# A change to a kernel

A Trainium2 kernel in Tile. Each change is traced through the code before it is run; then its result is given, and at the end why.

## The inputs

From the reference program:

~~~python
D_MODEL = 1024
BATCH = 1
SEQ = 512
DEPTH = 1
MEM_LEN = 256
CONV_CH = 512
CONV_GROUPS = 8
CONV_WIDTH = 3
MOBA_HEADS = 8
MOBA_HEAD_DIM = 64
MOBA_WIDTH = MOBA_HEADS * MOBA_HEAD_DIM
MOBA_BLOCK = 256
MOBA_TOPK = 3
MOBA_QCHUNK = 16
MEM_HEADS = 4
MEM_HEAD_DIM = 128
MEM_WIDTH = MEM_HEADS * MEM_HEAD_DIM
N_BRANCH = 3
IN_SPLITS = [CONV_CH, CONV_CH, CONV_CH, MOBA_WIDTH, MOBA_WIDTH, MOBA_WIDTH, MEM_WIDTH,
             D_MODEL, D_MODEL, D_MODEL]
IN_COLS = sum(IN_SPLITS)
D_FF = 2816
FFN_CONV_WIDTH = 3
EPS = 1e-6
kernel_name = "hybrid_gated_conv_moba_memxattn_block"
_drawn_inputs = setup_inputs
def setup_inputs(seed: int = 0) -> dict:
    key = jax.random.key(seed)
    ks = jax.random.split(key, 24)
    nrm = lambda k, shape, scale: jax.random.normal(k, shape, jnp.float32) * scale
    D = D_MODEL
    return {
        "x": nrm(ks[0], (BATCH, SEQ, D), 1.0),
        "mem": nrm(ks[1], (BATCH, MEM_LEN, D), 1.0),
        "g_mix": 1.0 + nrm(ks[2], (D,), 0.02),
        "w_in": nrm(ks[3], (D, IN_COLS), D ** -0.5),
        "b_gate": nrm(ks[4], (N_BRANCH * D,), 0.02),
        "conv_w": nrm(ks[5], (CONV_WIDTH, CONV_CH), CONV_WIDTH ** -0.5),
        "conv_b": nrm(ks[6], (CONV_CH,), 0.02),
        "moba_q_gain": 1.0 + nrm(ks[7], (MOBA_HEAD_DIM,), 0.02),
        "moba_k_gain": 1.0 + nrm(ks[8], (MOBA_HEAD_DIM,), 0.02),
        "g_mem": 1.0 + nrm(ks[9], (D,), 0.02),
        "w_mem_kv": nrm(ks[10], (D, 2 * MEM_WIDTH), D ** -0.5),
        "memq_gain": 1.0 + nrm(ks[11], (MEM_HEAD_DIM,), 0.02),
        "memk_gain": 1.0 + nrm(ks[12], (MEM_HEAD_DIM,), 0.02),
        "w_br_conv": nrm(ks[13], (CONV_CH, D), CONV_CH ** -0.5),
        "w_br_moba": nrm(ks[14], (MOBA_WIDTH, D), MOBA_WIDTH ** -0.5),
        "w_br_mem": nrm(ks[15], (MEM_WIDTH, D), MEM_WIDTH ** -0.5),
        "w_o": nrm(ks[16], (D, D), D ** -0.5),
        "g_ffn": 1.0 + nrm(ks[17], (D,), 0.02),
        "w_up": nrm(ks[18], (D, 2 * D_FF), D ** -0.5),
        "ffn_conv_w": nrm(ks[19], (FFN_CONV_WIDTH, D_FF), FFN_CONV_WIDTH ** -0.5),
        "ffn_conv_b": nrm(ks[20], (D_FF,), 0.02),
        "w_down": nrm(ks[21], (D_FF, D), D_FF ** -0.5),
    }
def setup_inputs(seed=0):
    import zlib
    import numpy as np
    out = dict(_drawn_inputs(seed))
    spreads = {}
    factors = {'g_mix': 2.931,
     'b_gate': 8.0,
     'conv_b': 21.052,
     'moba_q_gain': 25.127,
     'moba_k_gain': 30.624,
     'g_mem': 8.0,
     'memq_gain': 8.0,
     'memk_gain': 8.0,
     'g_ffn': 14.063,
     'ffn_conv_b': 19.57}
    for name, (base, spread) in spreads.items():
        noise = np.random.default_rng([zlib.crc32(name.encode()), seed]).standard_normal(out[name].shape)
        drawn = base * np.exp(spread * noise) if base else spread * noise
        out[name] = __import__('jax').numpy.asarray(drawn.astype(out[name].dtype))
    for name, factor in factors.items():
        out[name] = (out[name] * factor).astype(out[name].dtype)
    return out
~~~

## The kernel

This version passes the check below.

~~~python
from contextlib import ExitStack
import concourse.bass as bass
import concourse.bass_isa as bass_isa
import concourse.tile as tile
from concourse import mybir
from concourse._compat import with_exitstack
F32 = mybir.dt.float32
FR = mybir.dt.float32r
AF = mybir.ActivationFunctionType
ALU = mybir.AluOpType
RED = bass_isa.ReduceOp
AX = mybir.AxisListType
P = 128
S = 512
D = 1024
KD = D // P
ML = 256
NF = 22
EPS = 1e-6
NEG = -3.0e38
LOOK = 2
AHEAD = 5
NWARM = 16
FAST = frozenset(range(6, 21))
LEAD = 7
SPILL = (14, 15, 16, 17)
PLAN = """
x0 c0 c1 x1 c2 x2 q0 q1 x0 c0 c1 Q0 x1 c2 Q1 c3 x3 x4 q2 c4 x2 q1 c3 Q2 q3 x5 x6 c5 q4 x7 x3 Q3
x4 q2 c4 Q4 q3 x5 Q5 q5 q6 q7 x6 c5 Q6 q4 x7 q5 q6 q7 m0 m1 m2 m3 c6 m4 m5 m6 m7 R0 R0 m0 R0 R0
m1 R0 c7 m2 m3 c6 R0 R0 R0 R0 R0 m4 m5 m6 m7 c7 n0 n1 n2 n3 Q7 Q7 c8 c8 n4 n5 n6 n7 s0 s1 K0 K1
c9 c9 s2 s3 N0 c10 h0 N0 c10 N0 h0 N0 h0 N0 K2 c11 h1 c11 N0 h1 h1 K3 c12 h2 c12 N0 h2 N0 h2 N0
K0 K1 V0 V1 c13 h3 c13 h3 h3 V2 V3 K2 K3 c14 h4 c14 h4 h4 V4 V5 c15 h5 c15 h5 h5 V6 V7 N0 c16 h6
c16 h6 h6 C0 h7 h7 h7
"""
VEC = {}
_c = 0
for _n, _w in (
    ("g_mix", 8), ("g_mem", 8), ("g_ffn", 8), ("b_gate", 24),
    ("conv_w", 12), ("conv_b", 4),
    ("q_gain", 1), ("k_gain", 1), ("mq_gain", 1), ("mk_gain", 1),
    ("f_w", 66), ("f_b", 22),
):
    VEC[_n] = (_c, _w)
    _c += _w
NVEC = _c
T_B, T_C, T_X, T_Q, T_K, T_V, T_QM, T_G = 0, 4, 8, 12, 16, 20, 24, 28
def weight_units():
    u = []
    def inner(m, c, nk):
        u.extend((m, k, c) for k in range(nk))
    def outer(m, cs, nk):
        u.extend((m, k, c) for k in range(nk) for c in cs)
    outer("w_in", range(T_QM, T_QM + 4), KD)
    for c in range(4):
        inner("w_mem_kv", c, KD)
    outer("w_mem_kv", range(4, 8), KD)
    for c in range(4):
        for t in (T_C, T_X, T_B):
            inner("w_in", t + c, KD)
    for p in range(4):
        if p == 3:
            outer("w_in", range(T_V, T_V + 4), KD)
        inner("w_in", T_Q + p, KD)
        inner("w_in", T_K + p, KD)
    for g, m, ahead in ((0, "w_br_conv", 0), (2, "w_br_mem", 0), (1, "w_br_moba", AHEAD)):
        n = max(ahead, 1)
        for j in range(n):
            inner("w_in", T_G + 8 * g + j, KD)
        for j in range(8):
            inner(m, j, 4)
            if n + j < 8:
                inner("w_in", T_G + 8 * g + n + j, KD)
    outer("w_o", range(4), KD)
    for c in range(4, 8):
        inner("w_o", c, KD)
    outer("w_up", (0, NF, 1, NF + 1), KD)
    for f in range(2, NF):
        if f in FAST:
            for ks in (range(4), range(4, KD)):
                for c in (f, NF + f):
                    u.extend(("w_up", k, c) for k in ks)
        else:
            inner("w_up", f, KD)
            inner("w_up", NF + f, KD)
    outer("w_down", range(4), NF)
    for c in range(4, 8):
        inner("w_down", c, NF)
    return u
def piece_sizes(n):
    s = [2, 2, 4]
    while sum(s) < n:
        s.append(min(8, n - sum(s)))
    return s
@with_exitstack
def layer_kernel(ctx: ExitStack, tc: tile.TileContext, xT, memT, vecs, ws, outT):
    nc = tc.nc
    units = weight_units()
    sizes = piece_sizes(len(units))
    cp = ctx.enter_context(tc.tile_pool(name="cp", bufs=1))
    wp = ctx.enter_context(tc.tile_pool(name="wp", bufs=3))
    tp = ctx.enter_context(tc.tile_pool(name="tp", bufs=8))
    ps = ctx.enter_context(tc.tile_pool(name="ps", bufs=1, space=bass.MemoryType.PSUM))
    hp = ctx.enter_context(tc.tile_pool(name="hp", bufs=16))
    mp = ctx.enter_context(tc.tile_pool(name="mp", bufs=8))
    ctx.enter_context(tc.manual_schedule(engines={mybir.EngineType.PE}))
    mid = ctx.enter_context(ExitStack())
    cm = mid.enter_context(tc.tile_pool(name="cm", bufs=1))
    count = [0]
    def nm(s):
        count[0] += 1
        return f"{s}_{count[0]}"
    tmps = [0]
    def tmp(n=S, dt=F32):
        i = tmps[0]
        if i is not None:
            tmps[0] = (i + 1) % 10
            if i >= 8:
                return cm.tile([P, n], dt, tag="tmp", name=nm("tmp"), bufs=2)
        return tp.tile([P, n], dt, tag="tmp", name=nm("tmp"), bufs=8)
    PSB = {"acc": 4, "s": 2, "m": 2}
    def bank(tag="acc"):
        return ps.tile([P, 512], F32, tag=tag, name=nm(tag), bufs=PSB[tag])
    warm = cm.tile([P, ML], FR, name="warm")
    nc.vector.memset(warm.bitcast(F32), 0.0)
    vec = cp.tile([P, NVEC], F32, name="vec")
    nc.scalar.dma_start(vec, vecs)
    def V(name, i=0):
        c = VEC[name][0] + i
        return vec[:, c : c + 1]
    nc.scalar.preload_act_table_set("natural_log_exp_and_others")
    eps = cp.tile([P, 1], F32, name="eps")
    nc.vector.memset(eps, EPS)
    half_b = cp.tile([P, 24], F32, name="half_b")
    tasks = []
    clock = [0]
    def spawn(gen, delay=0):
        tasks.append([clock[0] + delay, gen])
    def advance():
        clock[0] += 1
        for t in list(tasks):
            if t[0] <= clock[0]:
                try:
                    t[0] = clock[0] + next(t[1])
                except StopIteration:
                    tasks.remove(t)
    st = {"u": 0, "left": 0, "off": 0, "loaded": 0, "dram": 0, "cut": 0, "use": 0, "n": 0, "look": 0}
    raws, cuts = {}, {}
    def load_piece():
        i = st["loaded"]
        if i >= len(sizes):
            return
        n = sizes[i]
        raw = wp.tile([P, 8 * P], F32, tag="raw", name=nm("raw"), bufs=3)
        d0 = st["dram"]
        nc.sync.dma_start(
            raw[:, : n * P], ws[d0 : d0 + n * P * P].rearrange("(p c) -> p c", p=P)
        )
        st["dram"] = d0 + n * P * P
        raws[i] = raw
        st["loaded"] = i + 1
    def cut_steps():
        i = st["cut"]
        if i >= len(sizes):
            return
        while st["loaded"] <= i:
            load_piece()
        m = sizes[i] * P
        raw = raws.pop(i)
        hi = wp.tile([P, 8 * P], FR, tag="hi", name=nm("hi"), bufs=3)
        lo = wp.tile([P, 8 * P], FR, tag="lo", name=nm("lo"), bufs=3)
        nc.scalar.activation(hi[:, :m], raw[:, :m], AF.Copy)
        st["cut"] = i + 1
        yield
        nc.vector.tensor_sub(lo[:, :m], raw[:, :m], hi[:, :m].bitcast(F32))
        cuts[i] = (hi, lo)
    def cut_piece():
        for _ in cut_steps():
            pass
    def take(want, n=1):
        for i in range(n):
            assert units[st["u"] + i] == want[i], (units[st["u"] + i], want[i])
        if st["left"] == 0:
            i = st["use"]
            st["use"] = i + 1
            while st["cut"] <= min(i + st["look"], len(sizes) - 1):
                cut_piece()
            while st["loaded"] < min(st["cut"] + 2, len(sizes)):
                load_piece()
            cuts.pop(i - 1, None)
            st["left"], st["off"] = sizes[i], 0
        assert st["left"] >= n
        hi, lo = cuts[st["use"] - 1]
        o = st["off"] * P
        st["off"] += n
        st["left"] -= n
        st["u"] += n
        return hi[:, o : o + n * P], lo[:, o : o + n * P]
    def passed(n):
        st["n"] += n
        while st["n"] >= 4:
            st["n"] -= 4
            advance()
    def mm3(out, l, r, start, stop):
        nc.tensor.matmul(out, l[0], r[0], start=start, stop=False)
        nc.tensor.matmul(out, l[1], r[0], start=False, stop=False)
        nc.tensor.matmul(out, l[0], r[1], start=False, stop=stop)
    def split_steps(dst, src, scale=None):
        hi, lo = dst
        if scale is None:
            nc.scalar.activation(hi, src, AF.Copy)
            yield
            nc.vector.tensor_sub(lo, src, hi.bitcast(F32))
        else:
            nc.scalar.activation(hi, src, AF.Copy, scale=scale)
            yield
            nc.vector.scalar_tensor_tensor(
                lo, src, scale, hi.bitcast(F32), op0=ALU.mult, op1=ALU.subtract
            )
    def split(dst, src, scale=None):
        for _ in split_steps(dst, src, scale):
            pass
    def proj_inner(mat, col, rhs, tag="acc"):
        out = bank(tag)
        nk = len(rhs)
        for k in range(nk):
            mm3(out, take([(mat, k, col)]), rhs[k], k == 0, k == nk - 1)
            if k < nk - 1:
                passed(1)
        return out
    def proj_outer(mat, cols, rhs, tags):
        outs = [bank(t) for t in tags]
        nk = len(rhs)
        for k in range(nk):
            for o, c in zip(outs, cols):
                mm3(o, take([(mat, k, c)]), rhs[k], k == 0, k == nk - 1)
            if k < nk - 1:
                passed(len(cols))
        return outs
    def small(n):
        return tp.tile([P, n], F32, tag=f"ty{n}", name=nm("ty"), bufs=6)
    def fold(dst, src, op):
        nc.vector.tensor_reduce(
            dst, src.rearrange("p (b i) -> p b i", i=32), axis=AX.X, op=op, apply_transpose=True
        )
    def spread(dst, src):
        n = src.shape[-1]
        nc.vector.transpose(
            dst.rearrange("p (b i) -> p b i", i=32),
            src.unsqueeze(2).to_broadcast([src.shape[0], n, 32]),
        )
    def join_steps(part, op, width=P, act=True):
        def shift(n):
            swap = small(part.shape[-1])
            for a in range(0, P, n):
                dst, src = swap[a : a + n, :], part[a ^ n : (a ^ n) + n, :]
                if act:
                    nc.scalar.activation(dst, src, AF.Copy)
                else:
                    nc.vector.tensor_copy(dst, src)
            return swap
        if width == P:
            swap = shift(64)
            yield
            nc.vector.tensor_tensor(part, part, swap, op=op)
            yield
        swap = shift(32)
        yield
        nc.vector.tensor_tensor(part, part, swap, op=op)
    def join(part, op, width=P):
        for _ in join_steps(part, op, width):
            pass
    def root_steps(w, v):
        s = small(v.shape[-1])
        nc.scalar.activation(s, v, AF.Ln, bias=eps)
        nc.scalar.activation(s, s, AF.Exp, scale=-0.5)
        yield
        nc.vector.scalar_tensor_tensor(w, v, EPS, s, op0=ALU.add, op1=ALU.mult)
        yield
        nc.vector.scalar_tensor_tensor(w, w, -0.5, s, op0=ALU.mult, op1=ALU.mult)
        yield
        nc.vector.scalar_tensor_tensor(w, w, 1.5, s, op0=ALU.add, op1=ALU.mult)
    def inv_root(v):
        w = small(v.shape[-1])
        for _ in root_steps(w, v):
            pass
        return w
    def row_steps(out, w, mean):
        part = small(mean.shape[-1] // 32)
        fold(part, mean, ALU.add)
        yield
        yield from join_steps(part, ALU.add, act=False)
        yield
        yield from root_steps(w, part)
        yield
        spread(out, w)
    def head_norm(q, gain, wait):
        n = q.shape[-1]
        sq = tmp()[:, :n]
        nc.scalar.activation(sq, q, AF.Square, scale=P ** -0.5)
        part = small(n // 32)
        fold(part, sq, ALU.add)
        join(part, ALU.add)
        r = inv_root(part)
        yield wait
        rows = tmp()[:, :n]
        spread(rows, r)
        nc.vector.scalar_tensor_tensor(q, q, gain, rows, op0=ALU.mult, op1=ALU.mult)
    yp = mid.enter_context(tc.tile_pool(name="yp", bufs=8))
    att = mid.enter_context(ExitStack())
    vp = att.enter_context(tc.tile_pool(name="vp", bufs=8))
    sp = att.enter_context(tc.tile_pool(name="sp", bufs=2))
    start = ExitStack()
    start.enter_context(
        tc.manual_schedule(
            engines={
                mybir.EngineType.DVE, mybir.EngineType.Activation, mybir.EngineType.SP
            }
        )
    )
    xr, mraw, xs = [], [], []
    def load_x(k):
        xr.append(mp.tile([P, S], F32, tag="mj", name=nm("xr")))
        nc.sync.dma_start(xr[k], xT[:, k, :])
    def load_mem(k):
        mr = vp.tile([P, 2, ML], F32, tag="v", name=nm("mr"))
        nc.sync.dma_start(mr, memT[:, k : k + 2, :])
        mraw.extend([mr[:, 0, :], mr[:, 1, :]])
    for step in "xwwxwxxwxxwxxmwmmm":
        if step == "x":
            load_x(len(xr))
        elif step == "w":
            load_piece()
        else:
            load_mem(len(mraw))
    ss_x = vp.tile([P, S], F32, tag="v", name="ss_x")
    rb = cm.tile([P, S], F32, name="rb")
    spots = [("st", 9)] * 8 + [("ph", 4)] * 3 + [("pl", 4)] * 3 + [("S", 2)] * 2
    spots = iter(spots)
    def spot():
        tag, n = next(spots)
        return sp.tile([P, 1280 if tag == "S" else S], FR, tag=tag, name=nm("xs"), bufs=n)[:, :S]
    junk = bank("s")
    for _ in range(NWARM):
        nc.tensor.matmul(junk[:, :ML], warm[:, :P], warm, start=True, stop=True)
    ss_m = sp.tile([P, ML], F32, tag="mb", name="ss_m", bufs=2)
    rmb = sp.tile([P, ML], F32, tag="mb", name="rmb", bufs=2)
    rmw = cp.tile([P, 8], F32, name="rmw")
    rmcol = cp.tile([P, 2], F32, name="rmcol")
    qacc = [bank("acc") for _ in range(4)]
    mh, hx, qm_n, kk, km, vm = ([] for _ in range(6))
    def x_split(k):
        xs.append((spot(), spot()))
        yield from split_steps(xs[k], xr[k], V("g_mix", k))
    def m_split(k):
        t = yp.tile([P, 2 * ML], FR, tag="yb", name=nm("mh"), bufs=8)
        mh.append((t[:, :ML], t[:, ML:]))
        yield from split_steps(mh[k], mraw[k], V("g_mem", k))
    def x_square(k):
        t = tmp() if k else ss_x
        nc.scalar.activation(t, xr[k], AF.Square, scale=D ** -0.5)
        yield
        if k:
            nc.vector.tensor_add(ss_x, ss_x, t)
    def m_square(k):
        t = tmp()[:, :ML] if k else ss_m
        nc.scalar.activation(t, mraw[k], AF.Square, scale=D ** -0.5)
        if k:
            nc.gpsimd.tensor_add(ss_m, ss_m, t)
        yield
    def q_scale(i):
        q = yp.tile([P, S], F32, tag="yr", name=nm("qmn"), bufs=7)
        nc.vector.tensor_mul(q, qacc[i], rb)
        qm_n.append(q)
        yield
    def h_steps(k):
        hl = tuple(hp.tile([P, S], FR, tag="h", name=nm("h")) for _ in range(2))
        nc.vector.scalar_tensor_tensor(
            xr[k], xr[k], V("g_mix", k), rb, op0=ALU.mult, op1=ALU.mult
        )
        yield
        hx.append(hl)
        yield from split_steps(hl, xr[k])
    def qm(k):
        for c in range(4):
            if k == KD - 1 and c == 2:
                yield
            mm3(qacc[c], take([("w_in", k, T_QM + c)]), xs[k], k == 0, k == KD - 1)
        yield
    def mem_k(c):
        acc = bank("s" if c < 2 else "acc")
        for k in range(KD):
            mm3(acc[:, :ML], take([("w_mem_kv", k, c)]), mh[k], k == 0, k == KD - 1)
        kk.append(tmp()[:, :ML])
        yield
        nc.scalar.activation(kk[c], acc[:, :ML], AF.Copy)
    vacc = []
    def mem_v(k):
        if k == 0:
            vacc.extend(bank("acc") for _ in range(2))
        w = take([("w_mem_kv", k, 4 + c) for c in range(4)], 4)
        for t in range(2):
            l = tuple(a[:, t * P : (t + 1) * P] for a in mh[k])
            mm3(vacc[t], l, w, k == 0, k == KD - 1)
        yield
    first = []
    def conv_c(i):
        first.append(proj_inner("w_in", T_C, xs))
        yield
    begin = {
        "x": x_split, "m": m_split, "q": x_square, "n": m_square, "h": h_steps,
        "c": lambda i: cut_steps(), "Q": qm, "K": mem_k, "V": mem_v, "C": conv_c, "s": q_scale,
        "R": lambda i: row_steps(rb, small(16), ss_x), "N": lambda i: row_steps(rmb, rmw, ss_m),
    }
    steps = {}
    for step in PLAN.split():
        if step not in steps:
            steps[step] = begin[step[0]](int(step[1:]))
        next(steps[step], None)
    st["look"] = LOOK
    start.close()
    nc.vector.tensor_scalar_mul(
        half_b, vec[:, VEC["b_gate"][0] : VEC["b_gate"][0] + 24], 0.5
    )
    def mem_values():
        for a in range(4):
            r = slice(32 * a, 32 * a + 32)
            nc.scalar.activation(rmcol[r, :], rmw[r, a:8:4], AF.Copy)
        for t in range(2):
            hl = tuple(vp.tile([P, S], FR, tag="v", name=nm("vm")) for _ in range(2))
            split(hl, vacc[t], rmcol[:, t : t + 1])
            vm.append(hl)
        yield 1
    spawn(mem_values(), 1)
    def mem_key(i):
        t = vp.tile([P, 2 * ML], FR, tag="v", name=nm("km"))
        hl = (t[:, :ML], t[:, ML : 2 * ML])
        km.append(hl)
        nc.vector.tensor_mul(kk[i], kk[i], rmb)
        yield from head_norm(kk[i], V("mk_gain"), 2)
        split(hl, kk[i])
    for i in range(4):
        spawn(mem_key(i), 2 + 4 * i)
    y_mem = []
    def mem_head(i):
        qh = (
            sp.tile([P, S], FR, tag="st", name=nm("qmh"), bufs=9),
            sp.tile([P, S], FR, tag="st", name=nm("qml"), bufs=9),
        )
        yield from head_norm(qm_n[i], V("mq_gain"), 4)
        split(qh, qm_n[i])
        yield 4
        sb = sp.tile([P, 1280], F32, tag="S", name=nm("S"), bufs=2)
        for t in range(2):
            acc = bank("s")
            l = tuple(a[:, t * P : (t + 1) * P] for a in km[i])
            mm3(acc, l, qh, True, True)
            nc.scalar.activation(sb[:, t * S : (t + 1) * S], acc, AF.Copy)
        mx = tmp()
        nc.vector.tensor_max(mx, sb[:, :S], sb[:, S : 2 * S])
        mb = sp.tile([P, S], F32, tag="mb", name=nm("mb"), bufs=2)
        nc.gpsimd.partition_all_reduce(mb, mx, P, RED.max)
        pr = []
        for t in range(2):
            a = sb[:, t * S : (t + 1) * S]
            nc.vector.tensor_sub(a, a, mb)
            nc.scalar.activation(a, a, AF.Exp, scale=128.0 ** -0.5)
            hl = tuple(
                sp.tile([P, S], FR, tag=g, name=nm(g), bufs=4) for g in ("ph", "pl")
            )
            split(hl, a)
            pr.append(hl)
        nc.vector.tensor_add(mx, sb[:, :S], sb[:, S : 2 * S])
        part = small(16)
        fold(part, mx, ALU.add)
        join(part, ALU.add)
        nc.vector.reciprocal(part, part)
        yield 6
        acc = bank("m")
        for t in range(2):
            l = tuple(a[:, i * P : (i + 1) * P] for a in vm[t])
            mm3(acc, l, pr[t], t == 0, t == 1)
        y = yp.tile([P, S], F32, tag="yr", name=nm("ymem"), bufs=7)
        s = tmp()
        spread(s, part)
        nc.vector.tensor_mul(y, acc, s)
        y_mem.append(y)
    for i in range(4):
        spawn(mem_head(i), 1 + 7 * i)
    def conv3(u, w, b):
        t = tmp()
        nc.scalar.activation(t, u[:, 0:S], AF.Identity, bias=b, scale=w[0])
        nc.vector.scalar_tensor_tensor(t, u[:, 1 : S + 1], w[1], t, op0=ALU.mult, op1=ALU.add)
        nc.vector.scalar_tensor_tensor(t, u[:, 2 : S + 2], w[2], t, op0=ALU.mult, op1=ALU.add)
        return t
    y_conv = []
    for c in range(4):
        src = xs if c == 0 else hx
        cc = tmp()
        if c == 0:
            nc.vector.tensor_mul(cc, first[0], rb)
            nc.vector.tensor_mul(cc, cc, rb)
        else:
            nc.scalar.activation(cc, proj_inner("w_in", T_C + c, src), AF.Copy)
        passed(1)
        acc = proj_inner("w_in", T_X + c, src)
        u = tp.tile([P, S + 2], F32, tag="u", name=nm("u"), bufs=2)
        nc.gpsimd.memset(u[:, 0:2], 0.0)
        nc.vector.tensor_mul(u[:, 2 : S + 2], acc, cc)
        t = conv3(u, [V("conv_w", 4 * i + c) for i in range(3)], V("conv_b", c))
        passed(1)
        acc = proj_inner("w_in", T_B + c, src)
        if c == 0:
            nc.vector.tensor_mul(t, t, rb)
        nc.vector.tensor_mul(t, acc, t)
        hl = tuple(yp.tile([P, S], FR, tag="yb", name=nm("yc"), bufs=8) for _ in range(2))
        split(hl, t)
        y_conv.append(hl)
        passed(1)
    qkn = [[None, None] for _ in range(4)]
    def halves(j):
        return slice(64 * j, 64 * j + 64), slice(64 - 64 * j, 128 - 64 * j)
    def pair(p):
        part = small(32)
        for i, first in enumerate((T_Q, T_K)):
            t = mp.tile([P, S], F32, tag="mj", name=nm("qkn"))
            qkn[p][i] = t
            acc = proj_inner("w_in", first + p, hx)
            nc.scalar.activation(t, acc, AF.Copy)
            sq = tmp()
            nc.scalar.activation(sq, acc, AF.Square, scale=64.0 ** -0.5)
            fold(part[:, 16 * i : 16 * i + 16], sq, ALU.add)
            passed(1)
        join(part, ALU.add, 64)
        r = inv_root(part)
        for i, gain in enumerate(("q_gain", "k_gain")):
            rows = tmp()
            spread(rows, r[:, 16 * i : 16 * i + 16])
            t = qkn[p][i]
            nc.vector.scalar_tensor_tensor(t, t, V(gain), rows, op0=ALU.mult, op1=ALU.mult)
    vt = []
    def values():
        accs = [bank("acc") for _ in range(4)]
        for k in range(KD):
            w = take([("w_in", k, T_V + c) for c in range(4)], 4)
            for t in range(4):
                l = tuple(a[:, t * P : (t + 1) * P] for a in hx[k])
                mm3(accs[t], l, w, k == 0, k == KD - 1)
            if k < KD - 1:
                passed(4)
        for t in range(4):
            tiles = []
            for i in range(2):
                w = vp.tile([P, S], FR, tag="v", name=nm("v"))
                vw = w.rearrange("p (q b c) -> p q b c", q=2, b=4)
                src = accs[t][:, 256 * i : 256 * i + 256]
                src = src.rearrange("p (q j c) -> p q j c", q=2, j=2)
                with tc.high_priority():
                    split((vw[:, :, 0:4:3, :], vw[:, :, 1:3, :]), src)
                tiles.append(w)
            vt.append(tiles)
        passed(4)
    OFF = (0, 512, 896, 1152)
    pairs, qs = {}, {}
    def moba_head(h):
        p, j = divmod(h, 2)
        own, oth = halves(j)
        kn = qkn[p][1][own, :]
        if j == 0:
            qs[p] = tuple(
                sp.tile([P, S], FR, tag="st", name=nm(n), bufs=9)
                for n in ("qh", "ql", "qh", "ql")
            )
            split(qs[p][:2], qkn[p][0])
            for a, b in zip(qs[p][:2], qs[p][2:]):
                for dst, src in (
                    (b[own, :], a[oth, :]), (b[oth, :], a[oth, :]), (a[oth, :], a[own, :])
                ):
                    nc.sync.dma_start(dst.bitcast(F32), src.bitcast(F32))
        q_hi, q_lo = qs[p][2 * j : 2 * j + 2]
        k2 = sp.tile([P, S], FR, tag="st", name=nm("k2"), bufs=9)
        nc.scalar.activation(k2[own, :], kn, AF.Copy)
        nc.vector.tensor_sub(k2[oth, :], kn, k2[own, :].bitcast(F32))
        yield 5
        sb = sp.tile([P, 1280], F32, tag="S", name=nm("S"), bufs=2)
        for t in range(4):
            q0 = min(P * t, 256)
            n = S - q0
            acc = bank("s")
            l = k2[:, t * P : (t + 1) * P]
            nc.tensor.matmul(acc[:, :n], l, q_hi[:, q0:], start=True, stop=False)
            nc.tensor.matmul(acc[:, :n], l, q_lo[:, q0:], start=False, stop=True)
            w = S - P * t
            nc.scalar.activation(sb[:, OFF[t] : OFF[t] + w], acc[:, n - w : n], AF.Copy)
            dg = sb[:, OFF[t] : OFF[t] + P]
            nc.gpsimd.affine_select(
                dg, dg, pattern=[[1, P]], compare_op=ALU.is_ge, fill=NEG,
                base=0, channel_multiplier=-1,
            )
            if t == 1:
                yield 1
        mx = tmp()
        nc.vector.tensor_copy(mx[:, 0:P], sb[:, 0:P])
        nc.vector.tensor_max(mx[:, P:], sb[:, P:S], sb[:, OFF[1] : OFF[1] + 384])
        for t in (2, 3):
            c = slice(P * t, S)
            nc.vector.tensor_max(mx[:, c], mx[:, c], sb[:, OFF[t] : OFF[t] + S - P * t])
        mb = sp.tile([P, S], F32, tag="mb", name=nm("mb"), bufs=2)
        nc.gpsimd.partition_all_reduce(mb, mx, P, RED.max)
        acc = None
        for t in range(4):
            w = S - P * t
            q0 = min(P * t, 256)
            n = S - q0
            a = sb[:, OFF[t] : OFF[t] + w]
            nc.vector.tensor_sub(a, a, mb[:, P * t :])
            nc.scalar.activation(a, a, AF.Exp, scale=0.125)
        for t in range(4):
            w = S - P * t
            q0 = min(P * t, 256)
            n = S - q0
            a = sb[:, OFF[t] : OFF[t] + w]
            hl = tuple(
                sp.tile([P, S], FR, tag=g, name=nm(g), bufs=4) for g in ("ph", "pl")
            )
            if w < n:
                for b in hl:
                    nc.gpsimd.memset(b[:, : n - w].bitcast(F32), 0.0)
            split(tuple(b[:, n - w : n] for b in hl), a)
            if t > 0:
                c = slice(P * t, S)
                nc.vector.tensor_add(sb[:, c], sb[:, c], a)
            if t == 3:
                part = small(16)
                fold(part, sb[:, :S], ALU.add)
                join(part, ALU.add)
                nc.vector.reciprocal(part, part)
            if t in (1, 3):
                yield 6 if t == 1 else 1
            else:
                last = hl
                continue
            if acc is None:
                acc = bank("m")
            for i, x in ((t - 1, last), (t, hl)):
                c0 = 256 * (p % 2) + P * j
                l = vt[i][p // 2][:, c0 : c0 + P]
                i0 = min(P * i, 256)
                for b in x:
                    nc.tensor.matmul(
                        acc[:, i0:], l, b[:, : S - i0],
                        start=i == 0 and b is x[0], stop=i == 3 and b is x[1],
                    )
        if j == 0:
            y = yp.tile([P, S], F32, tag="yr", name=nm("ym"), bufs=7)
            pairs[p] = (y, tmp())
        y, lt = pairs[p]
        nc.scalar.activation(y[own, :], acc[oth, :], AF.Copy)
        nc.vector.tensor_add(y[own, :], y[own, :], acc[own, :])
        spread(lt[own, :], part[own, :])
        if j == 1:
            nc.vector.tensor_mul(y, y, lt)
    for p in range(4):
        if p == 3:
            values()
        pair(p)
        if p == 0:
            for h in range(8):
                spawn(moba_head(h), 11 + 76 * h // 10)
    merged = [None] * 8
    def gate(g, j, z):
        acc = proj_inner("w_in", T_G + 8 * g + j, hx)
        i = 8 * g + j
        nc.scalar.activation(z, acc, AF.Tanh, bias=half_b[:, i : i + 1], scale=0.5)
        passed(1)
    def branch(g, mat, y, last=None, zs=()):
        zs = list(zs)
        for j in range(8):
            if len(zs) == 0:
                zs.append(tmp())
                gate(g, 0, zs[0])
            z = zs[j]
            acc = proj_inner(mat, j, y)
            if merged[j] is None:
                merged[j] = mp.tile([P, S], F32, tag="mj", name=nm("mj"))
                nc.vector.scalar_tensor_tensor(
                    merged[j], z, 1.0, acc, op0=ALU.add, op1=ALU.mult
                )
            else:
                nc.vector.scalar_tensor_tensor(z, z, 1.0, acc, op0=ALU.add, op1=ALU.mult)
                nc.vector.tensor_add(merged[j], merged[j], z)
            if last is not None:
                last(j)
            passed(1)
            if len(zs) < 8:
                zs.append(tmp())
                gate(g, len(zs) - 1, zs[-1])
    def split_y(src):
        out = []
        for a in src:
            hl = tuple(yp.tile([P, S], FR, tag="yb", name=nm("yb"), bufs=8) for _ in range(2))
            split(hl, a)
            out.append(hl)
        return out
    branch(0, "w_br_conv", y_conv)
    branch(2, "w_br_mem", split_y(y_mem))
    zs = []
    for j in range(AHEAD):
        zs.append(yp.tile([P, S], F32, tag="yr", name=nm("z"), bufs=7) if j < 3 else tmp())
        gate(1, j, zs[j])
    while tasks:
        advance()
    y_moba = split_y([pairs[p][0] for p in range(4)])
    att.close()
    op = mid.enter_context(tc.tile_pool(name="op", bufs=16))
    xres = op.tile([P, KD, S], F32, tag="xres", name="xres", bufs=1)
    nc.sync.dma_start(xres, xT)
    mg = []
    def merged_done(j):
        hl = tuple(op.tile([P, S], FR, tag="mg", name=nm("mg")) for _ in range(2))
        split(hl, merged[j], 0.5)
        mg.append(hl)
    branch(1, "w_br_moba", y_moba, merged_done, zs)
    x2, h2 = [], []
    ss_2 = yp.tile([P, S], F32, tag="yr", name="ss_2", bufs=7)
    dp = ctx.enter_context(tc.tile_pool(name="dp", bufs=1, space=bass.MemoryType.DRAM))
    x2d = dp.tile([KD, P, S], F32, name="x2d")
    md = {f: dp.tile([P, S], F32, name=f"md{f}") for f in SPILL}
    def residual(acc, k):
        x = mp.tile([P, S], F32, tag="mj", name=nm("x2"))
        nc.vector.tensor_add(x, acc, xres[:, k, :])
        hl = tuple(hp.tile([P, S], FR, tag="h", name=nm("h2")) for _ in range(2))
        split(hl, x, V("g_ffn", k))
        nc.sync.dma_start(x2d[k], x)
        x2.append(x)
        h2.append(hl)
        if k == 0:
            nc.scalar.activation(ss_2, x, AF.Square, scale=D ** -0.5)
        else:
            sq = tmp()
            nc.scalar.activation(sq, x, AF.Square, scale=D ** -0.5)
            nc.vector.tensor_add(ss_2, ss_2, sq)
    for k, acc in enumerate(proj_outer("w_o", range(4), mg, ["acc"] * 4)):
        residual(acc, k)
    for c in range(4, 8):
        residual(proj_inner("w_o", c, mg, tag="s"), c)
    mid.close()
    tmps[0] = None
    H = S // 2
    KH = KD // 2
    fm = ctx.enter_context(tc.tile_pool(name="fm", bufs=NF - 8 - len(SPILL), reuse_waits="tile"))
    fast = ExitStack()
    fs = fast.enter_context(tc.tile_pool(name="fs", bufs=1, reuse_waits="tile"))
    r2b = fs.tile([P, 2 * S], F32, tag="sx", name="r2b", bufs=3)[:, :S]
    mf = {}
    def taps(f):
        return [V("f_w", NF * i + f) for i in range(3)], V("f_b", f)
    up = ExitStack()
    up.enter_context(
        tc.manual_schedule(
            engines={
                mybir.EngineType.DVE, mybir.EngineType.Activation, mybir.EngineType.SP,
                mybir.EngineType.Pool,
            }
        )
    )
    steps = []
    jobs = {}
    now = [-1]
    def at(i, job):
        jobs.setdefault(max(i, now[0] + 1), []).append(job)
    def later(gen, wait=1):
        def go():
            if next(gen, "end") is None:
                at(now[0] + 1, go)
        if wait:
            at(now[0] + wait, go)
        else:
            go()
    assert st["left"] == 0 and st["cut"] == st["use"] + 2 and st["loaded"] == st["cut"] + 2
    base = st["cut"]
    done = {-1}
    PLACES = 6
    ends = [-1, -1, -1, -1, 3, 7]
    wanted = []
    cutn = [0]
    n_up = 2 * (NF - 2) + 2
    def load_next():
        while st["loaded"] - base < n_up:
            i = st["loaded"]
            m = i - base
            if m % 2 == 0:
                pool, before, bufs = fs, m - 4 if m > 4 else -1, 2
            else:
                pool, before, bufs = wp, {3: -1, 5: -1, 7: 0, 9: 1}.get(m, m - 8), 1
                if m % 8 == 3:
                    pool = fs
            if before not in done:
                break
            if pool is fs:
                tag = ("ra", "rb")[m % 2]
                raw = fs.tile([P, 8 * P], F32, tag=tag, name=nm(tag), bufs=bufs)
                d0 = st["dram"]
                nc.sync.dma_start(raw, ws[d0 : d0 + 8 * P * P].rearrange("(p c) -> p c", p=P))
                st["dram"] = d0 + 8 * P * P
                raws[i] = raw
                st["loaded"] = i + 1
            else:
                load_piece()
    def raw_done(i):
        done.add(i)
        load_next()
    def place(n):
        i = cutn[0]
        cutn[0] = i + 1
        pool = fs if i % PLACES in (1, 2, 3) else wp
        return tuple(
            pool.tile([P, 8 * P], FR, tag=t, name=nm(t), bufs=3)[:, :n] for t in ("hi", "lo")
        )
    def cut_at(first, last, src, raw=None, by_dma=False, lead=LEAD, known=None):
        out = []
        def high():
            a = src()
            n = a.shape[-1]
            out.extend(place(n))
            nc.scalar.activation(out[0], a, AF.Copy)
            if not by_dma:
                return
            nc.scalar.activation(out[1], a, AF.Copy, scale=-1.0)
            for c in range(0, n, 4 * P):
                c = slice(c, c + 4 * P)
                nc.gpsimd.dma_start(out[1][:, c], a[:, c], accum_op=ALU.add)
            if raw is not None:
                raw_done(raw)
        def low():
            nc.vector.tensor_sub(out[1], src(), out[0].bitcast(F32))
            if raw is not None:
                raw_done(raw)
        def put(h):
            if known:
                known(h)
            at(h, high)
            if not by_dma:
                at(h + 1, low)
        wanted.append((first - lead, last, put))
        return out
    def cut_raw(i, first, last, by_dma=False, lead=LEAD):
        return cut_at(first, last, lambda: raws[base + i], i, by_dma, lead)
    def put_cuts():
        h = 0
        for early, last, put in sorted(wanted, key=lambda w: w[0]):
            h = max(h, early, ends[-PLACES] + 1)
            ends.append(last)
            put(h)
    def blocks(hl, k, n=1):
        return tuple(a[:, k * P : (k + n) * P] for a in hl)
    accs = []
    def outer_step(w, k, i):
        def go():
            if not accs:
                accs.extend(bank("acc") for _ in range(4))
            for j in (i, i + 1):
                mm3(accs[j], blocks(w, 4 * (k % 2) + j), h2[k], k == 0, k == KD - 1)
        return go
    at(0, lambda: nc.scalar.preload_act_table_set("natural_log_exp_and_others"))
    for i in range(4):
        w = list(cuts.pop(base - 2 + i)) if i < 2 else cut_raw(i - 2, 4 * i, 4 * i + 3, lead=8)
        for k in (2 * i, 2 * i + 1):
            for j in (0, 2):
                steps.append((outer_step(w, k, j), None))
    chain = row_steps(r2b, small(16), ss_2)
    def factors(n):
        for _ in range(n):
            next(chain, None)
    at(0, lambda: factors(6))
    at(1, lambda: factors(9))
    hn = [None] * KD
    def norm(k):
        nc.vector.scalar_tensor_tensor(
            x2[k], x2[k], V("g_ffn", k), r2b, op0=ALU.mult, op1=ALU.mult
        )
    def norm_split(k):
        hn[k] = tuple(hp.tile([P, S], FR, tag="h", name=nm("hn")) for _ in range(2))
        split(hn[k], x2[k])
    for k in range(KD):
        at(2 + k // 2, lambda k=k: norm(k))
        at(max(6 + k // 2, 2 * k + 2), lambda k=k: norm_split(k))
    def taps_of(f, u, b):
        ws, bias = taps(f)
        t = tmp()
        nc.scalar.activation(t, u[:, 0:S], AF.Identity, bias=bias, scale=ws[0])
        yield
        yield
        for i in (1, 2):
            nc.vector.scalar_tensor_tensor(
                t, u[:, i : S + i], ws[i], t, op0=ALU.mult, op1=ALU.add
            )
        yield
        nc.scalar.activation(t, t, AF.Silu)
        yield
        yield
        gate_up(f, b, t)
    def gate_up(f, b, t):
        if f in SPILL:
            nc.vector.tensor_mul(t, b, t)
            nc.sync.dma_start(md[f], t)
            mf[f] = None
            return
        n = sum(m is not None for m in mf.values())
        pool, tag = (fm, "mf") if n < NF - 8 - len(SPILL) else (mp, "mj")
        m = pool.tile([P, S], F32, tag=tag, name=nm("mf"))
        nc.vector.tensor_mul(m, b, t)
        mf[f] = m
    us = [tp.tile([P, S + 2], F32, tag="u", name=nm("u"), bufs=2) for _ in range(2)]
    for u in us:
        nc.gpsimd.memset(u[:, 0:2], 0.0)
    def padded():
        us.append(us.pop(0))
        return us[-1]
    def first_pairs():
        for f in range(2):
            u, b = padded(), tmp()
            nc.vector.tensor_mul(u[:, 2 : S + 2], accs[2 * f], r2b)
            nc.vector.tensor_mul(b, accs[2 * f + 1], r2b)
            later(taps_of(f, u, b), 0)
    at(16, first_pairs)
    sums = [[] for _ in range(4)]
    raw_sums = {}
    def sum_rows(k):
        if k % 2 == 0:
            raw_sums[k] = [tmp() for _ in range(4)]
        top, low, c = x2[k], x2[k + KH], slice(H * (k % 2), H * (k % 2) + H)
        t1, t2, t3, t4 = (r[:, c] for r in raw_sums[k & ~1])
        nc.vector.tensor_sub(t1, top[:, H:], top[:, :H])
        nc.vector.tensor_sub(t2, low[:, H:], t1)
        yield
        nc.vector.tensor_sub(t3, low[:, H:], top[:, H:])
        nc.vector.tensor_sub(t4, low[:, :H], t2)
    def sum_split(k, n):
        hl = tuple(fs.tile([P, S], FR, tag="t", name=nm("t"), bufs=16) for _ in range(2))
        split(hl, raw_sums[k][n])
        sums[n].extend(tuple(a[:, H * i : H * i + H] for a in hl) for i in range(2))
    for k in range(KH):
        later_at = 24 + 8 * (k // 2) + 2 * (k % 2)
        at(later_at, lambda k=k: later(sum_rows(k), 0))
    for k in range(0, KH, 2):
        for n in range(4):
            at(28 + 4 * k + n, lambda k=k, n=n: sum_split(k, n))
    def rows(k0, c0):
        return [tuple(a[:, c0 : c0 + H] for a in hn[k]) for k in range(k0, k0 + KH)]
    def plain_pair(f):
        tags = ("acc", "acc") if f % 2 else ("s", "m")
        ws, bias = taps(f)
        box = {}
        def mms(w, h, j):
            def go():
                if j == 0:
                    box[h] = bank(tags[h])
                for k in (2 * j, 2 * j + 1):
                    mm3(box[h], blocks(w, k), hn[k], k == 0, k == KD - 1)
            return go
        def conv():
            acc, t = box[0], tmp()
            box["t"] = t
            nc.scalar.activation(t, acc, AF.Identity, bias=bias, scale=ws[2])
            yield
            for i in (1, 2):
                nc.vector.scalar_tensor_tensor(
                    t[:, i:], acc[:, : S - i], ws[2 - i], t[:, i:], op0=ALU.mult, op1=ALU.add
                )
            yield
            nc.scalar.activation(t, t, AF.Silu)
        for h in range(2):
            s = len(steps)
            by_dma = f < min(FAST) and (h == 1 or f < 4)
            w = cut_raw(2 * (f - 2) + 2 + h, s, s + 3, by_dma, LEAD + 4 if by_dma else LEAD)
            after = (lambda: later(conv(), 0), lambda: gate_up(f, box[1], box["t"]))[h]
            for j in range(4):
                steps.append((mms(w, h, j), after if j == 3 else None))
    def product(out, w, o, r, first):
        for k in range(KH):
            l = blocks(w, o + k)
            for x, (a, b) in enumerate(((l[0], r[k][0]), (l[1], r[k][0]), (l[0], r[k][1]))):
                nc.tensor.matmul(
                    out[:, :H], a, b, start=first and k == 0 and x == 0,
                    stop=k == KH - 1 and x == 2, skip_group_check=not first,
                )
    def fast_head(f):
        tags = ("acc",) * 4 if f % 2 else ("s", "m", "s", "m")
        s = len(steps)
        i1 = 2 * (f - 2) + 2
        n = KH * P
        q = {}
        def sums_1():
            r1, r2 = raws[base + i1], raws[base + i1 + 1]
            q["sx"] = fs.tile([P, 2 * n], F32, tag="sx", name=nm("sx"), bufs=3)
            nc.vector.tensor_sub(q["sx"][:, n:], r1[:, :n], r1[:, n:])
            nc.gpsimd.dma_start(r1[:, n:], r2[:, n:], accum_op=ALU.add)
        def sums_2():
            nc.vector.tensor_sub(q["sx"][:, :n], raws[base + i1 + 1][:, n:], q["sx"][:, n:])
        def sums_at(h):
            at(h - 2, sums_1)
            at(h - 1, sums_2)
        wx = cut_at(s, s + 1, lambda: q["sx"], known=sums_at)
        w1 = cut_raw(i1, s + 2, s + 3, lead=LEAD - 1)
        def p6():
            q["y"], q["z"], q["x"], q["w"] = (bank(t) for t in tags)
            q["v"] = tmp()
            product(q["y"], wx, 0, sums[1], True)
        def p6_done():
            nc.scalar.activation(q["v"][:, :H], q["y"][:, :H], AF.Copy)
        def p1_done():
            v = q["v"]
            nc.vector.tensor_add(v[:, H:], q["x"][:, :H], v[:, :H])
            nc.vector.tensor_add(v[:, :H], q["z"][:, :H], v[:, H:])
        def p5_done():
            q["b"] = tmp()
            nc.vector.tensor_add(q["b"][:, H:], q["w"][:, :H], q["v"][:, :H])
        steps.extend((
            (p6, p6_done),
            (lambda: product(q["z"], wx, KH, sums[2], True), None),
            (lambda: product(q["x"], w1, 0, rows(0, 0), True), p1_done),
            (lambda: product(q["w"], w1, KH, sums[0], True), p5_done),
        ))
        return q
    def fast_tail(f, q):
        t = len(steps)
        i2 = 2 * (f - 2) + 3
        n = KH * P
        def sums_4():
            sx = q["sx"]
            nc.vector.tensor_sub(sx[:, :n], raws[base + i2][:, :n], sx[:, :n])
        w2 = cut_raw(i2, t, t + 1, by_dma=True, lead=LEAD + 3)
        w4 = cut_at(t + 2, t + 2, lambda: q["sx"][:, :n], known=lambda h: at(h - 2, sums_4))
        def p4_done():
            nc.vector.tensor_add(q["b"][:, :H], q["z"][:, :H], q["v"][:, H:])
            q["u"] = padded()
        def p2_done():
            nc.scalar.activation(q["u"][:, 2 : H + 2], q["x"][:, :H], AF.Copy)
        def p3_done():
            nc.vector.tensor_add(q["u"][:, H + 2 :], q["w"][:, :H], q["v"][:, H:])
            later(taps_of(f, q["u"], q["b"]), 0)
        steps.extend((
            (lambda: product(q["z"], w2, KH, sums[3], False), p4_done),
            (lambda: product(q["x"], w2, 0, rows(KH, 0), False), p2_done),
            (lambda: product(q["w"], w4, 0, rows(KH, H), False), p3_done),
        ))
    tail = None
    for f in range(2, NF - 1):
        this = (f, fast_head(f)) if f in FAST else plain_pair(f)
        if tail:
            fast_tail(*tail)
        tail = this
    if tail:
        fast_tail(*tail)
    assert NF - 1 not in FAST and cutn[0] == 0
    end = len(steps)
    last = [cut_raw(n_up - 2 + i, end + 4 * i, end + 4 * i + 3) for i in range(2)]
    put_cuts()
    load_next()
    while jobs or now[0] < end - 1:
        now[0] += 1
        for job in jobs.pop(now[0], ()):
            job()
        if now[0] < end:
            go, after = steps[now[0]]
            go()
            if after:
                after()
    up.close()
    fast.close()
    i = base + n_up - 2
    cuts.update({i: tuple(last[0]), i + 1: tuple(last[1])})
    st.update(u=st["u"] + 8 * (2 * NF - 2), use=i, cut=i + 2, look=1)
    conv_acc = proj_inner("w_up", NF - 1, hn, tag="s")
    ws_, bias = taps(NF - 1)
    t = tmp()
    nc.scalar.activation(t, conv_acc, AF.Identity, bias=bias, scale=ws_[2])
    for i in (1, 2):
        nc.vector.scalar_tensor_tensor(
            t[:, i:], conv_acc[:, : S - i], ws_[2 - i], t[:, i:], op0=ALU.mult, op1=ALU.add
        )
    nc.scalar.activation(t, t, AF.Silu)
    gate_up(NF - 1, proj_inner("w_up", 2 * NF - 1, hn, tag="m"), t)
    st["look"] = LOOK
    fd = ctx.enter_context(tc.tile_pool(name="fd", bufs=2 * NF - 16, reuse_waits="tile"))
    mlp = []
    for f in SPILL:
        mf[f] = fd.tile([P, S], F32, tag="mf", name=nm("mf"), bufs=len(SPILL))
        nc.sync.dma_start(mf[f], md[f])
    for f in range(NF):
        pool, tag = (fd, "m") if f < NF - 8 else (hp, "h")
        hl = tuple(pool.tile([P, S], FR, tag=tag, name=nm("m")) for _ in range(2))
        split(hl, mf[f])
        mlp.append(hl)
    def stream(c):
        x = tmp()
        nc.sync.dma_start(x, x2d[c])
        return x
    def finish(acc, c, o, cols=slice(0, S)):
        nc.vector.tensor_add(o[:, cols], acc[:, cols], o[:, cols])
        nc.sync.dma_start(outT[c * P : (c + 1) * P, cols], o[:, cols])
    outs = [stream(c) for c in range(4)]
    for c, acc in enumerate(proj_outer("w_down", range(4), mlp, ["acc"] * 4)):
        finish(acc, c, outs[c])
    for c in range(4, 7):
        o = stream(c)
        finish(proj_inner("w_down", c, mlp, tag="s"), c, o)
    parts = [(bank(), slice(0, S // 2)), (bank(), slice(S // 2, S))]
    head = NF - 8
    o = stream(7)
    ws = []
    for k in range(NF):
        ws.append(take([("w_down", k, 7)]))
        if k < head:
            for acc, cols in parts:
                mm3(acc[:, cols], ws[k], tuple(a[:, cols] for a in mlp[k]), k == 0, False)
    for acc, cols in parts:
        for k in range(head, NF):
            mm3(acc[:, cols], ws[k], tuple(a[:, cols] for a in mlp[k]), False, k == NF - 1)
        finish(acc, 7, o, cols)
def kernel(**inputs):
    import numpy as np
    import concourse.bacc as bacc
    from concourse.bass_utils import run_bass_kernel_spmd
    a = {n: np.asarray(v) for n, v in inputs.items()}
    def chunks(v):
        return v.reshape(-1, P).T
    vec = np.concatenate(
        [
            chunks(a["g_mix"]), chunks(a["g_mem"]), chunks(a["g_ffn"]), chunks(a["b_gate"]),
            chunks(a["conv_w"].reshape(-1)), chunks(a["conv_b"]),
            np.tile(a["moba_q_gain"], 2)[:, None], np.tile(a["moba_k_gain"], 2)[:, None],
            a["memq_gain"][:, None], a["memk_gain"][:, None],
            chunks(a["ffn_conv_w"].reshape(-1)), chunks(a["ffn_conv_b"]),
        ],
        axis=1,
    )
    units = weight_units()
    ws = np.empty(len(units) * P * P, np.float32)
    pos = u = 0
    for n in piece_sizes(len(units)):
        dst = ws[pos : pos + n * P * P].reshape(P, n, P)
        for i in range(n):
            m, k, c = units[u + i]
            dst[:, i, :] = a[m][k * P : (k + 1) * P, c * P : (c + 1) * P]
        pos += n * P * P
        u += n
    def chan_major(v):
        return v[0].T.reshape(KD, P, -1).transpose(1, 0, 2)
    arrays = {
        "xT": chan_major(a["x"]), "memT": chan_major(a["mem"]), "vecs": vec, "ws": ws,
    }
    arrays = {n: np.ascontiguousarray(v) for n, v in arrays.items()}
    nc = bacc.Bacc("TRN2", target_bir_lowering=False, num_devices=1)
    args = [
        nc.dram_tensor(n, v.shape, mybir.dt.from_np(v.dtype), kind="ExternalInput").ap()
        for n, v in arrays.items()
    ]
    args.append(nc.dram_tensor("outT", (D, S), F32, kind="ExternalOutput").ap())
    with tile.TileContext(nc, schedule_with_timeline_sim=True) as tc:
        layer_kernel(tc, *args)
    r = run_bass_kernel_spmd(nc, [arrays], core_ids=[0])
    return np.ascontiguousarray(r.results[0]["outT"].T)[None]
~~~

## The check

Each version is built for the chip and then run in the instruction-level simulator with its race detector on. The run must end, and the outputs must be finite and agree with the reference within bounds. A version can fail by a data race, a semaphore race, a deadlock, NaN or inf, wrong values, a read of memory that it has not written, or a refusal by the build. The simulator fills memory that was never written with NaN and refuses most reads of bytes that still belong to an earlier tile. Tile gives a tile its slot at its first write; tiles of one tag take their slots in the order in which the code first writes them, while other ready work may be reordered; a deadlock over slots is found when the kernel is built.

## Change 1, to the kernel above

~~~diff
--- before.py
+++ after.py
@@ -21,7 +21,7 @@
 LOOK = 2
 AHEAD = 5
 NWARM = 16
-FAST = frozenset(range(6, 21))
+FAST = frozenset(range(5, 21))
 LEAD = 7
 SPILL = (14, 15, 16, 17)
 PLAN = """
@@ -780,7 +780,7 @@
     base = st["cut"]
     done = {-1}
     PLACES = 6
-    ends = [-1, -1, -1, -1, 3, 7]
+    ends = [-1, 3, 7, -1, -1, -1]
     wanted = []
     cutn = [0]
     n_up = 2 * (NF - 2) + 2
@@ -812,7 +812,7 @@
     def place(n):
         i = cutn[0]
         cutn[0] = i + 1
-        pool = fs if i % PLACES in (1, 2, 3) else wp
+        pool = wp if i % PLACES < 3 else fs
         return tuple(
             pool.tile([P, 8 * P], FR, tag=t, name=nm(t), bufs=3)[:, :n] for t in ("hi", "lo")
         )
@@ -940,11 +940,11 @@
         split(hl, raw_sums[k][n])
         sums[n].extend(tuple(a[:, H * i : H * i + H] for a in hl) for i in range(2))
     for k in range(KH):
-        later_at = 24 + 8 * (k // 2) + 2 * (k % 2)
+        later_at = 22 + 6 * (k // 2) + 2 * (k % 2)
         at(later_at, lambda k=k: later(sum_rows(k), 0))
     for k in range(0, KH, 2):
         for n in range(4):
-            at(28 + 4 * k + n, lambda k=k, n=n: sum_split(k, n))
+            at(27 + 3 * k + n, lambda k=k, n=n: sum_split(k, n))
     def rows(k0, c0):
         return [tuple(a[:, c0 : c0 + H] for a in hn[k]) for k in range(k0, k0 + KH)]
     def plain_pair(f):
@@ -971,7 +971,7 @@
             nc.scalar.activation(t, t, AF.Silu)
         for h in range(2):
             s = len(steps)
-            by_dma = f < min(FAST) and (h == 1 or f < 4)
+            by_dma = f < min(FAST) and (h == 1 or f == 3)
             w = cut_raw(2 * (f - 2) + 2 + h, s, s + 3, by_dma, LEAD + 4 if by_dma else LEAD)
             after = (lambda: later(conv(), 0), lambda: gate_up(f, box[1], box["t"]))[h]
             for j in range(4):
~~~

### Trace

1. Hunks in order.
 - `FAST` gains 5. This reorders the `w_up` units for f=5 and swaps its plain pair for a fast head and tail (tags `sx`, `t`, `tmp`, four `acc` banks).
 - `ends` is permuted.
 - `place` gives places 0-2 to `wp` and 3-5 to `fs` (tags `hi`, `lo`).
 - `sum_rows` and `sum_split` move earlier (`tmp`, `t`).
 - `by_dma` no longer holds for f=2, h=0.

2. Unit order. With f=5 in `FAST`, the piece at i1=8 holds k 0-3 of columns 5 and 27, and i2=9 holds k 4-7. That is the layout `fast_head` reads with `r1[:, :n]`, `r1[:, n:]`. The host packs from the same `weight_units()`, eight units per piece as before, so later offsets do not move.

3. Do `ends` and `place` agree? The assert fixes `cut == use + 2`, so the three `wp` slots hold base-3 (finished), base-2 (steps 0-3) and base-1 (steps 4-7). The first three `wp` places therefore free at -1, 3, 7, and `fs` is empty. The list `[-1, 3, 7, -1, -1, -1]` states exactly that.

4. Cut schedule by hand, as (put, last):
 - Cuts 0-3: (0,11), (4,15), (9,19), (9,23).
 - Cuts 4-7: f3 (13,27) and (17,31); f4 (25,35) and (25,39).
 - Cuts 8-13: f5 wx (33,41), f5 w1 (36,43), f6 wx (37,45), f5 w2 (38,49), f6 w1 (40,47), f5 w4 (43,50).
 - Cuts 14-17: f7 wx 44, f6 w2 45, f7 w1 47, f6 w4 50. The places they reuse end at 41, 43, 45, 49.
 No cut is pushed past its need. The two puts at 9 keep list order by stable sort, so `place` indices match `ends`.

5. Could the last two cuts lie in `fs`, which `fast.close()` releases before `proj_inner("w_up", NF - 1, ...)` reads them? Cuts total 2 + 6 + 16*4 + 2 = 74. Their early times are end-7 and end-3, after the last w4 at end-8, so they are 72 and 73. Modulo 6 these are 0 and 1, both under `i % PLACES < 3`, hence `wp`. The next ordinary cut takes the third `wp` slot, last held by a cut whose product ran inside the loop.

6. Are raws present when f=5 asks? `sums_1` runs at 31 and needs m=8 and 9. m=6 waits for 2, whose `raw_done` is now in `low` at step 10; it then loads, well before its cut at 25. m=8 waits for 4, done at 13; m=9 waits for 1, done at 5. Both load at 13. f6 needs 10 and 11 at 35; 10 waits for 6, done at 26. f7 needs 12 at 42; 12 waits for 8, done at 37. No missing key in `raws`.

7. `sums_4` for f5 reads raw 9 at 41, although w2 marks it done at 38. Its slot goes to m=17, which queues behind m=16, which waits for 12, done at 48. The old bytes stay until after the read.

8. Sums. `sum_rows` runs at 22, 24, 28, 30, finishing one step later; `sum_split` at 27-30 and 33-36. Each split follows both halves of its tile. p6 at step 40 needs `sums[1]`, whose k=2 split is at 34; `sums[2]`, `sums[0]` and `sums[3]` are ready by 36. Eight splits use sixteen `t` tiles, equal to `bufs=16`.

9. The two `raw_sums` sets now overlap, so could eight `tmp` slots jam fixed queues? Write order: four tiles from `first_pairs` (0-3), f2's t (4), the first set (5-8), f3's t (9), the second set (10-13), f4's t (14), f5's v (15) and b (16). Tile 13, written at 29, needs tile 5, last read at 27. Tile 12 needs f2's t, gone at 23; tile 16 needs tile 8, read at 30. At 28-29 about six are live. No wait points forward.

10. PSUM. f5 takes four `acc` banks at 40; f3's two were released by 31 and the outer four by step 16. f7 takes them at 51, after `p3_done` at 50. f6 takes `s`, `m` twice at 44, after f4's gate at 39. `sx`: `r2b` last serves at 16, f5 and f6 use the other slots, and f8's first write at 49 follows f5's `w4` at 43-44.

11. f2, h=0 without DMA: `high` at 9, `low` on VectorE at 10, used from 16. The operands are the SBUF ones other cuts already have. `x2` tiles are read until 31; `mp` tiles for `mf` come only after ten `fm` tiles, past f=9.

12. Numerics: sixteen fast columns instead of fifteen, with the same formula on another block; error per block is alike.

13. Weighing: nothing found fails. The riskiest new access is the pair of final weight cuts read after `fast.close()`, closed by `pool = wp if i % PLACES < 3 else fs` with indices 72 and 73. The overlapping `tmp` tiles come second and close by count. A pass is expected.

Verdict before the run: it passes the check (chance of passing: 88 in 100).

### Result

The version passed the check. It also gave the right result on a Trainium2 chip.

## Why change 1 passed

A near version deadlocked:

~~~text
DeadlockException: Deadlock detected!
Tile ra_984_4867 (needed by I-4868, InstDMACopy from kernel.py::803) is waiting for a slot of tag 'ra' of pool 'fs' (bufs=2); all of that tag's slots are held by ra_941_4669, ra_947_4701.
Tile tmp_964_4783 (needed by I-4796, InstTensorTensor from kernel.py::937) is waiting for a slot of tag 'tmp' of pool 'tp' (bufs=8); all of that tag's slots are held by tmp_953_4731, tmp_954_4734, tmp_955_4736, tmp_956_4739, tmp_960_4778, tmp_961_4780, tmp_962_4781, tmp_963_4782.
If the tiles on a line above must be live at the same time, raise bufs= for their tag or give some of them another tag.
[cut]
~~~

From that version to this one:

~~~diff
--- before.py
+++ after.py
@@ -941,9 +941,9 @@
         sums[n].extend(tuple(a[:, H * i : H * i + H] for a in hl) for i in range(2))
     for k in range(KH):
-        later_at = 20 + 6 * (k // 2) + 2 * (k % 2)
+        later_at = 22 + 6 * (k // 2) + 2 * (k % 2)
         at(later_at, lambda k=k: later(sum_rows(k), 0))
     for k in range(0, KH, 2):
         for n in range(4):
-            at(24 + 3 * k + n, lambda k=k, n=n: sum_split(k, n))
+            at(27 + 3 * k + n, lambda k=k, n=n: sum_split(k, n))
     def rows(k0, c0):
         return [tuple(a[:, c0 : c0 + H] for a in hn[k]) for k in range(k0, k0 + KH)]
~~~

The place that separates the two versions is the `tmp` ring of eight slots around the first `sum_rows`. `first_pairs` at step 16 takes four tiles (`b` and `t` for f=0 and f=1). Their `gate_up` multiplies come five steps later, at 21. f=2's `t` is added at 19, making five. With `later_at` set to `22 + 6 * (k // 2) + 2 * (k % 2)`, the first set of four starts at 22, when only f=2's `t` is left: five live tiles.

The near version starts at 20 and writes `t4` at 21. Its continuation stands ahead of the two `gate_up` jobs in `jobs[21]`, because `sum_rows` was queued when the steps were built. So 5 + 4 = 9 tiles are needed, and VectorE, manually scheduled in written order, stops at `t4` before the multiplies that would free slots.

The message fits. Tile tmp_964 waits at a TensorTensor. The holders tmp_953 to 956 are likely the four `first_pairs` tiles, tmp_960 f=2's `t`, and tmp_961 to 963 `t1` to `t3`. The `ra` line is likely downstream, since loads wait on VectorE's `low`. The rule comes from the code (`bufs=8`, the `jobs` order) and the message. The `27` offset was moved too; its own effect was not run.

The trace in hindsight. The forecast was right. Step 9 decided it by testing `tmp` as a ring, and its tile order and read steps recount correctly. It checked tiles 12, 13 and 16, but not the pair that the near version breaks: tile 8 (`t4`, written at 23) needs tile 0, freed by `gate_up` at 21, two steps of margin, the same as tile 13 has over tile 5. "No wait points forward" is true, though that pair was not shown. Step 13 ranked the final weight cuts first; the near run puts the `tmp` tiles there. Recounts of cuts (74, places 0 and 1), raw loads, `t` (16) and `sx` agree. Step 12's error claim rested on likeness; the check and the chip run show only that the outputs stay right for these inputs, not the error of each block.

To carry over. When jobs on a manually scheduled engine move earlier, count the live tiles of each shared tag at every first write, including tiles of older work whose freeing instruction comes later in the same step's job list.
